# A change to a kernel

A Trainium2 kernel in raw Bass for eight cores. Each change is traced through the code before it is run; then its result is given, and at the end why.

## The inputs

From the reference program:

~~~python
D_MODEL = 1024
BATCH = 8
SEQ = 4096
DEPTH = 1
MIX_WIDTH = D_MODEL
ATT_HEAD_DIM = 64
ATT_HEADS = (MIX_WIDTH // 2) // ATT_HEAD_DIM
ATT_KV_HEADS = max(1, ATT_HEADS // 4)
ATT_GROUP = ATT_HEADS // ATT_KV_HEADS
ATT_SCALE = ATT_HEAD_DIM ** -0.5
WINDOW = 128
BLOCK = WINDOW
N_BUCKETS = 32
MAX_DISTANCE = 128
HG_DK = 128
HG_DV = 128
HG_HEADS = (MIX_WIDTH // 2) // HG_DV
CHUNK = 64
N_EXPERTS = 32
TOP_K = 4
D_FF = D_MODEL
SWIGLU_LIMIT = 7.0
SWIGLU_ALPHA = 1.702
EPS = 1e-5
ATT_Q = ATT_HEADS * ATT_HEAD_DIM
ATT_KV = ATT_KV_HEADS * ATT_HEAD_DIM
HG_K = HG_HEADS * HG_DK
HG_V = HG_HEADS * HG_DV
OUT_IN = ATT_Q + HG_V
IN_SIZES = (ATT_Q, ATT_KV, ATT_KV, HG_K, HG_K, HG_V, HG_V)
IN_COLS = sum(IN_SIZES)
IN_SPLITS = tuple(sum(IN_SIZES[:j + 1]) for j in range(len(IN_SIZES) - 1))
kernel_name = 'hymba_swa_sink_hgrn2_moe_adaln'
def setup_inputs(seed: int = 0) -> dict:
    key = jax.random.key(seed)
    ks = jax.random.split(key, 24)
    f32 = jnp.float32
    L = DEPTH
    def nrm(k, shape, scale):
        return scale * jax.random.normal(k, shape, f32)
    return {
        'x': nrm(ks[0], (BATCH, SEQ, D_MODEL), 1.0),
        'c': nrm(ks[1], (BATCH, D_MODEL), 1.0),
        'w_ada': nrm(ks[2], (L, D_MODEL, 6 * D_MODEL), 0.5 * D_MODEL ** -0.5),
        'b_ada': nrm(ks[3], (L, 6 * D_MODEL), 0.02),
        'g_mix': 1.0 + nrm(ks[4], (L, D_MODEL), 0.02),
        'w_in': nrm(ks[5], (L, D_MODEL, IN_COLS), D_MODEL ** -0.5),
        'b_in': nrm(ks[6], (L, IN_COLS), 0.02),
        'attn_sinks': nrm(ks[7], (L, ATT_HEADS), 0.5),
        'rel_bias': nrm(ks[8], (N_BUCKETS, ATT_HEADS), 0.5),
        'hg_lb': nrm(ks[9], (L + 1, HG_K), 1.0),
        'hg_norm_w': 1.0 + nrm(ks[10], (L, HG_DV), 0.02),
        'w_out': nrm(ks[11], (L, OUT_IN, D_MODEL), OUT_IN ** -0.5),
        'b_out': nrm(ks[12], (L, D_MODEL), 0.02),
        'g_ffn': 1.0 + nrm(ks[13], (L, D_MODEL), 0.02),
        'w_router': nrm(ks[14], (L, D_MODEL, N_EXPERTS), D_MODEL ** -0.5),
        'b_router': nrm(ks[15], (L, N_EXPERTS), 0.01),
        'w_gate_up': nrm(ks[16], (L, N_EXPERTS, D_MODEL, 2 * D_FF), D_MODEL ** -0.5),
        'b_gate_up': nrm(ks[17], (L, N_EXPERTS, 2 * D_FF), 0.02),
        'w_down': nrm(ks[18], (L, N_EXPERTS, D_FF, D_MODEL), D_FF ** -0.5),
        'b_down': nrm(ks[19], (L, N_EXPERTS, D_MODEL), 0.02),
        'g_final': 1.0 + nrm(ks[20], (D_MODEL,), 0.02),
    }
~~~

## The kernel

This version passes the check below. Parts that the changes do not touch are left out, as marked.

~~~python
import contextlib
import math
import numpy as np
import concourse.bass as bass
import concourse.mybir as mybir
from concourse.bass_utils import run_bass_kernel_spmd
F32 = mybir.dt.float32
BF16 = mybir.dt.bfloat16
AF = mybir.ActivationFunctionType
ALU = mybir.AluOpType
AX = mybir.AxisListType
D = 1024
NE = 32
EPS = 1e-5
ATT_SCALE = 64 ** -0.5
IN_COLS = 2816
NEG = -30000.0
PV_C, PV_GMIX, PV_GFFN, PV_BADA, PV_BIN, PV_BQ, PV_LB, PV_NW, PV_SINK, PV_BGU = 0, 8, 16, 24, 72, 94, 98, 106, 107, 111
NPV = PV_BGU + 512
TT = 256
STRIDE = 4096
NS = TT // 128
MAXT = 4 * 4096 // TT + NE // 2
# ... lines 24 to 27 left out
OP_NS = {"pe": 230, "act": 620, "dve": 700, "pool": 1270, "sp": 80}
LAT_NS = {"pe": 250, "act": 180, "dve": 120, "pool": 180, "sp": 0}
class Sched:
    STREAMS = ("pe", "act", "dve", "pool", "sp")
    def __init__(self):
        self.ops = {s: [] for s in self.STREAMS}
        self.last_write = {}
        self.readers = {}
        self.dma_counts = {}
        self.last_dma = {}
        self.recorded = []
    def add(self, stream, fn, r=(), w=(), dma=None, ns=None, lat=None, act_set=None):
# ... lines 40 to 44 left out
        op.stream, op.fn, op.dma, op.sig, op.tok = stream, fn, dma is not None, False, None
# ... lines 46 to 62 left out
        op.after = [d for d, raw in deps.values()]
# ... lines 64 to 68 left out
        for d, raw in deps.values():
            if d.dma or d.stream != stream or op.dma:
                need = True
            else:
                need = stream != "pe"
            if need:
                op.deps.append(d)
                d.sig = True
        for x in r:
            self.readers.setdefault(x, []).append(op)
        for x in w:
            self.last_write[x] = op
            self.readers[x] = []
        if op.dma:
            c = self.dma_counts.get(dma, 0) + 16
            self.dma_counts[dma] = c
            op.tok = (("dma", dma), c)
        self.ops[stream].append(op)
        return op
    def hop(self, op, user):
        if user.chain is op or (user.stream == op.stream == "pe"):
            return 0
        return op.lat
    def links(self):
        before = [sorted({d.n for d in op.after} | ({op.chain.n} if op.chain is not None else set())) for op in self.recorded]
        users = [[] for _ in before]
        for i, ids in enumerate(before):
            for d in ids:
                users[d].append(i)
        return before, users
    def place(self, before, after, hop, rank, sets):
# ... lines 100 to 107 left out
        for i, op in enumerate(ops):
            if left[i] == 0:
                ready[op.stream].append(i)
        while len(seq) < len(ops):
            best = None
            for s in self.STREAMS:
                t0 = free[s]
                for i in ready[s]:
                    start = max(t0, at[i])
                    if sets and s == "act" and ops[i].act_set is not None and ops[i].act_set != cur_set:
                        key = (start + 1300, rank[i], i, s)
                    else:
                        key = (start, rank[i], i, s)
                    if best is None or key < best:
# ... lines 122 to 129 left out
            ready[s].remove(i)
            seq.append(i)
            for u in after[i]:
                at[u] = max(at[u], end[i] + hop(i, u))
                left[u] -= 1
                if left[u] == 0:
                    ready[ops[u].stream].append(u)
        return seq, end
    def order(self, rounds):
        ops = self.recorded
        before, users = self.links()
        def hop(i, u):
            return self.hop(ops[i], ops[u])
        path = [0] * len(ops)
        for i in range(len(ops) - 1, -1, -1):
            path[i] = ops[i].ns + max([hop(i, u) + path[u] for u in users[i]], default=0)
        best = None
        rank = [-x for x in path]
        for r in range(rounds):
            seq, end = self.place(before, users, hop, rank, True)
            if best is None or max(end) < best[0]:
                best = (max(end), seq)
            if r + 1 < rounds:
                _, back = self.place(users, before, lambda i, u: hop(u, i), [-x for x in end], False)
                rank = [-x for x in back]
        self.ops = {s: [ops[i] for i in best[1] if ops[i].stream == s] for s in self.STREAMS}
        return best[0]
    def emit(self, nc, es, tag):
        for s in self.STREAMS:
            c = 0
            for op in self.ops[s]:
                if not op.dma and op.sig:
                    c += 1
                    op.tok = (("eng", s), c)
        keys = [("eng", s) for s in self.STREAMS] + [("dma", k) for k in self.dma_counts]
        sems = {}
        for k in keys:
            sems[k] = es.enter_context(nc.semaphore("%s_%s_%s" % (tag, k[0], k[1])))
        with nc.Block() as block:
            sched = self
            def run_stream(s, eng):
                waited = {}
                for op in sched.ops[s]:
                    need = {}
                    for d in op.deps:
                        k, v = d.tok
                        if k[0] == "dma" and k[1].startswith("T:"):
                            v = sched.dma_counts[k[1]]
                        if need.get(k, 0) < v:
                            need[k] = v
                    for k, v in need.items():
                        if waited.get(k, 0) < v:
                            eng.wait_ge(sems[k], v)
                            waited[k] = v
                    ins = op.fn(eng)
                    if op.dma:
                        ins.then_inc(sems[op.tok[0]], 16)
                    elif op.sig:
                        ins.then_inc(sems[op.tok[0]], 1)
                if s == "sp":
                    for k, c in sched.dma_counts.items():
                        if waited.get(("dma", k), 0) < c:
                            eng.wait_ge(sems[("dma", k)], c)
            @block.tensor
            def _(e):
                run_stream("pe", e)
            @block.scalar
            def _(e):
                run_stream("act", e)
            @block.vector
            def _(e):
                run_stream("dve", e)
            @block.gpsimd
            def _(e):
                run_stream("pool", e)
            @block.sync
            def _(e):
                run_stream("sp", e)
def moe(nc, keep, gt2bc, AB, pv, identb, cnt, pad, w_gu, w_dn, hs, ys):
    with contextlib.ExitStack() as es:
        def sb(name, shape, dt=F32):
            return es.enter_context(nc.sbuf_tensor(name, list(shape), dt))
        def sem(name):
            return keep.enter_context(nc.semaphore("m_" + name))
        NW = 3
        WG = [sb("WG%d" % i, [128, 8, 2 * D], BF16) for i in range(NW)]
        WD = [sb("WD%d" % i, [128, 8, D], BF16) for i in range(NW)]
        hrow = sb("hrow", [128, NS, D], BF16)
        hTm = sb("hTm", [128, 8, TT], BF16)
        aTm = sb("aTm", [128, 8, TT], BF16)
        GB = sb("GB", [128, 2, TT])
        UB = sb("UB", [128, 3, TT])
        SB_ = sb("SB", [128, 2, TT])
        XB = sb("XB", [128, 2, TT])
        Y = sb("Y", [128, NS, D])
        ZT = sb("ZT", [128, D], BF16)
        PG = [es.enter_context(nc.psum_tensor("pg%d" % i, [128, 512], F32)) for i in range(2)]
        PT = [es.enter_context(nc.psum_tensor("pt%d" % i, [128, 4, TT], BF16)) for i in range(2)]
        PD = [es.enter_context(nc.psum_tensor("pd%d" % i, [128, 512], F32)) for i in range(2 * NS)]
        zr, hld, hfree, hTr, tr_, gur, guf, gr, sgr, dv, actr, dr, yr, yst, wf = [
            sem(n) for n in ("zr", "hld", "hfree", "hTr", "tr", "gur", "guf", "gr", "sgr", "dv", "actr", "dr", "yr", "yst", "wf")]
        wl, wd, fl = [[sem("%s%d" % (n, i)) for i in range(NW + 1)] for n in ("wl", "wd", "fl")]
        def take(e, s, n=1):
            e.wait_ge(s, n).then_inc(s, -n)
        def free(e, v):
            h = v.val
            if isinstance(h, bass.RegisterHandles):
                h = h.handles[0]
            e.free_register(h)
        def each_tile(e, regs, ex, body):
            for reg, c in zip(regs, (NE + ex, 2 * NE + ex)):
                e.reg_load(reg, cnt[0:1, c:c + 1])
            with e.If_ne(regs[0], 0):
                with e.Fori(0, regs[0]) as i:
                    body(NS)
                free(e, i)
            e.end_ifs()
            with e.If_ne(regs[1], 0):
                body(1)
            e.end_ifs()
        def counts(e):
            return e.alloc_register("nfull"), e.alloc_register("nhalf")
        with nc.Block() as block:
            @block.sync
            def _(e):
                regs = counts(e)
                row = e.alloc_register("row")
                def load(ns):
                    w = ns * 128
                    take(e, hfree)
                    v = e.snap(row, min_val=0, max_val=NE * STRIDE - w)
                    e.dma_start(out=hrow[:, 0:ns, :], in_=hs[bass.DynSlice(v, w), :].rearrange("(s p) c -> p s c", p=128)).then_inc(hld, 16)
                    vc = e.get_value_cache()
                    free(e, vc.lookup(v * D))
                    free(e, vc.lookup(v * D * 2))
                    free(e, v)
                    e.reg_add(row, row, w)
                e.wait_ge(zr, 1)
                for ex in range(NE):
                    e.wait_ge(fl[ex % (NW + 1)], 16 * (ex // (NW + 1) + 1))
                    e.reg_mov(row, ex * STRIDE)
                    each_tile(e, regs, ex, load)
                take(e, hfree)
                e.dma_start(out=hrow[:, 0, :], in_=hs[0:128, :]).then_inc(hld, 16)
            def transposes(e):
                take(e, hld, 16)
                for sub in range(NS):
                    for kc in range(8):
                        ins = e.transpose(out=PT[kc // 4][:, kc % 4, sub * 128:(sub + 1) * 128], in_=hrow[:, sub, kc * 128:(kc + 1) * 128], identity=identb[:, :])
                ins.then_inc(tr_, 1)
            @block.tensor
            def _(e):
                regs = counts(e)
                e.wait_ge(zr, 1)
                transposes(e)
                for ex in range(NE):
                    W, WDs = WG[ex % NW], WD[ex % NW]
                    def body(ns):
                        w = ns * 128
                        take(e, hTr)
                        for c in range(8):
                            take(e, guf)
                            for gu in range(2):
                                for kc in range(8):
                                    ins = e.matmul(PG[c % 2][:, gu * w:(gu + 1) * w], lhsT=W[:, kc, c * 256 + gu:c * 256 + 256:2], rhs=hTm[:, kc, 0:w],
                                                   start=(kc == 0), stop=(kc == 7))
                            ins.then_inc(gur, 1)
                        transposes(e)
                        for kc in range(8):
                            take(e, actr)
                            for sub in range(ns):
                                for dh in range(2):
                                    ins = e.matmul(PD[sub * 2 + dh][:, :], lhsT=aTm[:, kc, sub * 128:(sub + 1) * 128],
                                                   rhs=WDs[:, kc, dh * 512:(dh + 1) * 512], start=(kc == 0), stop=(kc == 7))
                        ins.then_inc(dr, 1)
                    e.wait_ge(wl[ex % NW], 64 * (ex // NW + 1))
                    e.wait_ge(wd[ex % NW], 32 * (ex // NW + 1))
                    each_tile(e, regs, ex, body)
            def evict_T(e):
                take(e, tr_)
                for kc in range(8):
                    ins = e.activation(out=hTm[:, kc, :], in_=PT[kc // 4][:, kc % 4, :], func=AF.Identity,
                                       scale=AB[:, 16 + kc:17 + kc], bias=AB[:, 24 + kc:25 + kc])
                ins.then_inc(hTr, 1)
                e.sem_inc(hfree, 1)
            @block.scalar
            def _(e):
                regs = counts(e)
                row = e.alloc_register("yrow")
                e.reg_mov(row, 0)
                e.sem_inc(hfree, 1)
                evict_T(e)
                def body(ns):
                    w = ns * 128
                    for c in range(8):
                        take(e, gr)
                        e.activation(out=SB_[:, c % 2, 0:w], in_=GB[:, c % 2, 0:w], func=AF.Sigmoid, scale=1.702).then_inc(sgr, 1)
                    evict_T(e)
                    take(e, yr)
                    v = e.snap(row, min_val=0, max_val=MAXT * TT - w)
                    e.dma_start(out=ys[bass.DynSlice(v, w), :].rearrange("(s p) c -> p s c", p=128), in_=Y[:, 0:ns, :]).then_inc(yst, 16)
                    vc = e.get_value_cache()
                    free(e, vc.lookup(v * D))
                    free(e, vc.lookup(v * D * 4))
                    free(e, v)
                    e.reg_add(row, row, w)
                for ex in range(NE):
                    each_tile(e, regs, ex, body)
                e.wait_ge(yst, 16)
            @block.vector
            def _(e):
                regs = counts(e)
                e.sem_inc(guf, 2)
                e.sem_inc(yst, 16)
                for ex in range(NE):
                    def body(ns):
                        w = ns * 128
                        def mul_sig(c):
                            take(e, sgr)
                            e.tensor_tensor(out=XB[:, c % 2, 0:w], in0=GB[:, c % 2, 0:w], in1=SB_[:, c % 2, 0:w], op=ALU.mult).then_inc(dv, 1)
                        def act_out(c):
                            take(e, dv)
                            e.scalar_tensor_tensor(out=aTm[:, c, 0:w], in0=UB[:, c % 3, 0:w], scalar=8.0, in1=XB[:, c % 2, 0:w],
                                                   op0=ALU.min, op1=ALU.mult).then_inc(actr, 1)
                        for c in range(8):
                            bc = PV_BGU + ex * 16 + c * 2
                            if c >= 2:
                                act_out(c - 2)
                            take(e, gur)
                            e.tensor_scalar(GB[:, c % 2, 0:w], PG[c % 2][:, 0:w], pv[:, bc:bc + 1], 7.0, op0=ALU.add, op1=ALU.min).then_inc(gr, 1)
                            e.tensor_scalar(UB[:, c % 3, 0:w], PG[c % 2][:, w:2 * w], pv[:, bc + 1:bc + 2], -6.0, op0=ALU.add, op1=ALU.max).then_inc(guf, 1)
                            if c >= 1:
                                mul_sig(c - 1)
                        mul_sig(7)
                        act_out(6)
                        act_out(7)
                        take(e, yst, 16)
                        take(e, dr)
                        for sub in range(ns):
                            for dh in range(2):
                                ins = e.tensor_tensor(out=Y[:, sub, dh * 512:(dh + 1) * 512], in0=PD[sub * 2 + dh][:, :],
                                                      in1=gt2bc[:, dh * 512:(dh + 1) * 512], op=ALU.mult)
                        ins.then_inc(yr, 1)
                    each_tile(e, regs, ex, body)
                    e.sem_inc(wf, 1)
            @block.gpsimd
            def _(e):
                def load_w(ex):
                    b = ex % NW
                    for q in range(4):
                        e.dma_start(out=WG[b][:, 2 * q:2 * q + 2, :],
                                    in_=w_gu[ex, q * 256:(q + 1) * 256, :].rearrange("(k p) n -> p k n", p=128)).then_inc(wl[b], 16)
                    for q in range(2):
                        e.dma_start(out=WD[b][:, 4 * q:4 * q + 4, :],
                                    in_=w_dn[ex, q * 512:(q + 1) * 512, :].rearrange("(k p) n -> p k n", p=128)).then_inc(wd[b], 16)
                e.memset(hrow[:, 1, :], 0.0)
                e.memset(ZT[:, :], 0.0).then_inc(zr, 1)
                def fill(ex):
                    e.indirect_dma_start(out=hs, out_offset=bass.IndirectOffsetOnAxis(ap=pad[:, ex:ex + 1], axis=0),
                                         in_=ZT[:, :], in_offset=None).then_inc(fl[ex % (NW + 1)], 16)
                e.wait_ge(zr, 1)
                fill(0)
                for ex in range(NE):
                    if ex >= NW:
                        e.wait_ge(wf, ex - NW + 1)
                    load_w(ex)
                    if ex + 1 < NE:
                        fill(ex + 1)
def final(nc, keep, acc, ys, gfin, b_dn, cst, gt2bc, comb, W4a, IDa, POSa, adj, iota_e, out, SEQ):
    S = Sched()
    NB = 5
    NG = 5
    NT = SEQ // 128
    with contextlib.ExitStack() as es:
        def sb(name, shape, dt=F32):
            return es.enter_context(nc.sbuf_tensor(name, list(shape), dt))
        XF = sb("XF", [128, NB, D])
        G = sb("G", [128, NG * 4, D])
        OF = sb("OF", [128, 2, D])
        SQ = sb("SQf", [128, D], BF16)
        gfbc = sb("gfbc", [128, D])
        st = sb("st", [128, 3 * NB])
        OH = sb("OHf", [128, 4 * (NT - 1), NE])
        PF = sb("PF", [128, NT, 4])
        PI = sb("PI", [128, NT, 4], I32)
        bdn = sb("bdn", [32, D])
        idf = sb("idf", [128, 128])
        CT = sb("CTf", [32, 2, 128])
        PC = [es.enter_context(nc.psum_tensor("pc%d" % i, [128, 512], F32)) for i in range(2)]
        PF2 = [es.enter_context(nc.psum_tensor("pf%d" % i, [128, 512], F32)) for i in range(4)]
        S.add("sp", lambda e: e.dma_start(out=bdn[:, :], in_=b_dn), w=["bdn"], dma="bdn")
        S.add("sp", lambda e: e.dma_start(out=idf[:, :], in_=cst[:, 0:128]), w=["idf"], dma="idf")
        S.add("sp", lambda e: e.dma_start(out=gfbc[:, :], in_=gfin.partition_broadcast(128)), w=["gf"], dma="gf")
        def rows_of(t0, t1):
            n4 = 4 * (t1 - t0)
            oh = OH[:, 0:n4, :]
            ida, pf, pi, pos = [a[:, t0:t1, :].rearrange("p t k -> p (t k)") for a in (IDa, PF, PI, POSa)]
            pin = ["PI%d" % t for t in range(t0, t1)]
            S.add("dve", lambda e: e.tensor_tensor(out=oh, in0=iota_e.unsqueeze(1).to_broadcast([128, n4, NE]),
                                                   in1=ida.unsqueeze(2).to_broadcast([128, n4, NE]), op=ALU.is_equal), w=["OH"])
            S.add("dve", lambda e: e.tensor_tensor(out=oh, in0=oh, in1=adj[:, :].unsqueeze(1).to_broadcast([128, n4, NE]), op=ALU.mult),
                  r=["OH"], w=["OH"])
            S.add("dve", lambda e: e.tensor_reduce(out=pf, in_=oh, axis=AX.X, op=ALU.add), r=["OH"], w=["PF"])
            S.add("dve", lambda e: e.tensor_tensor(out=pi, in0=pf, in1=pos, op=ALU.add), r=["PF"], w=pin)
        def load(t):
            b = t % NB
            S.add("sp", lambda e: e.dma_start(out=XF[:, b, :], in_=acc[t * 128:(t + 1) * 128, :]), w=["X%d" % b], dma="x%d" % b)
        def gather(t):
            for k in range(4):
                gk = (t % NG) * 4 + k
                S.add("pool", lambda e, k=k, gk=gk: e.indirect_dma_start(out=G[:, gk, :], out_offset=None, in_=ys,
                                                                         in_offset=bass.IndirectOffsetOnAxis(ap=PI[:, t, k:k + 1], axis=0)),
                      r=["PI%d" % t], w=["G%d" % gk], dma="g%d" % gk)
        def bias(t):
            p = t % 2
            S.add("pe", lambda e: e.transpose(out=PC[p][0:32, 0:128], in_=comb[:, t, :], identity=idf[:, :]), r=["idf"], w=["pbc%d" % p])
            S.add("act", lambda e: e.copy(out=CT[:, p, :], in_=PC[p][0:32, 0:128]), r=["pbc%d" % p], w=["CT%d" % p])
            for dh in range(2):
                q = 2 * p + dh
                S.add("pe", lambda e, dh=dh, q=q: e.matmul(PF2[q][:, :], lhsT=CT[:, p, :], rhs=bdn[:, dh * 512:(dh + 1) * 512], start=True, stop=True),
                      r=["CT%d" % p, "bdn"], w=["pbf%d" % q])
# ... lines 451 to 465 left out
        def finish(t):
            b, o = t % NB, t % 2
            rstd = st[:, 3 * b + 2:3 * b + 3]
            S.add("dve", lambda e: e.scalar_tensor_tensor(out=OF[:, o, :], in0=XF[:, b, :], scalar=rstd, in1=gfbc[:, :], op0=ALU.mult, op1=ALU.mult),
                  r=["X%d" % b, "rt%d" % b, "gf"], w=["O%d" % o])
            S.add("act", lambda e: e.dma_start(out=out[t * 128:(t + 1) * 128, :], in_=OF[:, o, :]), r=["O%d" % o], w=["out%d" % t], dma="o%d" % o)
        rows_of(0, 1)
        rows_of(1, NT)
        S.add("dve", lambda e: e.tensor_tensor(out=bdn[:, :], in0=bdn[:, :], in1=gt2bc[0:32, :], op=ALU.mult), r=["bdn"], w=["bdn"])
        for t in range(min(NB, NT)):
            load(t)
# ... lines 477 to 489 left out
        finish(NT - 1)
        S.emit(nc, keep, "f")
def build(SEQ=4096):
    nc = bass.Bass("TRN2", target_bir_lowering=False)
    NGRP = SEQ // 1024
    def din(name, shape):
        return nc.dram_tensor(name, list(shape), F32, kind="ExternalInput").ap()
# ... lines 497 to 509 left out
    brt = din("brt", [1, NE])
    w_gu = din("w_gu", [NE, D, 2 * D])
    w_dn = din("w_dn", [NE, D, D])
    b_dn = din("b_dn", [NE, D])
    gfin = din("gfin", [1, D])
    out = nc.dram_tensor("out", [SEQ, D], F32, kind="ExternalOutput").ap()
    scr = nc.dram_tensor("scr", [8, 2, 256], F32, kind="Internal").ap()
    hs = nc.dram_tensor("hs", [NE * STRIDE, D], BF16, kind="Internal").ap()
    ys = nc.dram_tensor("ys", [MAXT * TT, D], F32, kind="Internal").ap()
    acc = nc.dram_tensor("acc", [SEQ, D], F32, kind="Internal").ap()
    S = Sched()
    lane_stack = []
    def A(stream, fn, r=(), w=(), dma=None, **kw):
        if lane_stack:
            lane_stack[-1].append((stream, fn, tuple(r), tuple(w), dma, kw))
        else:
            S.add(stream, fn, r=r, w=w, dma=dma, **kw)
    def record(*calls):
        lane_stack.append([])
        for f, *args in calls:
            f(*args)
        return lane_stack.pop()
    def weave(*lanes):
        lanes = [ln for ln in lanes if ln]
        pos = [0] * len(lanes)
        while True:
            live = [i for i in range(len(lanes)) if pos[i] < len(lanes[i])]
            if not live:
                break
            i = min(live, key=lambda j: pos[j] / len(lanes[j]))
            stream, fn, r, w, dm, kw = lanes[i][pos[i]]
            A(stream, fn, r=r, w=w, dma=dm, **kw)
            pos[i] += 1
    with contextlib.ExitStack() as keep, contextlib.ExitStack() as es:
        def sbk(name, shape, dt=F32):
            return keep.enter_context(nc.sbuf_tensor(name, list(shape), dt))
        def sb(name, shape, dt=F32):
            return es.enter_context(nc.sbuf_tensor(name, list(shape), dt))
        def psum(name, shape, dt=F32):
            return es.enter_context(nc.psum_tensor(name, list(shape), dt))
        NTOK = SEQ // 128
        NSL = SEQ // 512
        gt2bc = sbk("gt2bc", [128, D])
        pv = sbk("pv", [128, NPV])
        identb = sbk("identb", [128, 128], BF16)
        cnt = sbk("cnt", [1, 3 * NE], I32)
        W4a = sbk("W4a", [128, NTOK, 4])
        IDa = sbk("IDa", [128, NTOK, 4])
        POSa = sbk("POSa", [128, NTOK, 4])
        cst2t = sbk("cst2t", [128, 256])
        adj = sbk("adj", [128, NE])
        AB = sbk("AB", [128, 32])
        comb = sbk("comb", [128, NTOK, NE])
        pad = sbk("pad", [128, NE], I32)
        x1 = sb("x1", [128, 2, D])
        x3 = sb("x3", [128, 4, D])
        xn = sb("xn", [128, 2, D], BF16)
        hT = sb("hT", [128, 8, 512], BF16)
        hx = sb("hx", [128, 2, D], BF16)
        RING = 4
        ring = sb("ring", [128, RING, 8, 256], BF16)
        Wd = sb("Wd", [128, 8, D], BF16)
        HG = sb("HG", [128, 12, 512])
        G2 = sb("G2", [128, 9, 512])
        AT = sb("AT", [128, 2, 512])
        den = sb("den", [128, 2, 256])
        PTb = sb("PTb", [128, 4, 512], BF16)
        BS = sb("BS", [128, 7, 512], BF16)
        XSb = sb("XSb", [128, 4, 512], BF16)
        E = sb("E", [128, 2, 8, 128])
        xT = sb("xT", [128, 8, 128])
        rows = sb("rows", [1, D], BF16)
        bvb = sb("bvb", [128, 640])
        wr = sb("wr", [128, 8, NE])
        brbc = sb("brbc", [128, NE])
        ident32 = sb("ident32", [128, 128])
        maskb = sb("maskb", [128, 4, 128], BF16)
        sc0 = sb("sc0", [128, 512], BF16)
        utri = sb("utri", [128, 128], BF16)
        onesf = sb("onesf", [128, 128])
        onesb = sb("onesb", [128, 128], BF16)
        zt = sb("zt", [128, 128])
        modT = sb("modT", [128, 48])
        sm = sb("sm", [128, 40])
        relbt = sb("relbt", [32, 8])
        qT = sb("qT", [128, 4, 4, 128], BF16)
        kT = sb("kT", [128, 2, 640], BF16)
        vA = sb("vA", [128, 2, 5, 128], BF16)
        aT = sb("aT", [128, 4, 512], BF16)
        mTh = sb("mTh", [128, 4, 512], BF16)
        hiA = sb("hiA", [128, 2, 4, 512], BF16)
        KDT = sb("KDT", [128, 4, 128], BF16)
        state = sb("state", [128, 4, 128])
        ST = sb("ST", [128, 7, 128])
        statebf = sb("statebf", [128, 4, 128], BF16)
        SBF = sb("SBF", [128, 7, 128], BF16)
# ... lines 606 to 608 left out
        PB = [psum("pb%d" % i, [128, 512]) for i in range(7)]
        PBh = psum("pbh", [128, 1024], BF16)
        N0, N1, S0, AV, G0, G1, R0 = range(7)
        def pbn(i):
            return "pb%d" % i
        lbd, lb, oml, esink = sm[:, 8:12], sm[:, 12:16], sm[:, 16:20], sm[:, 20:24]
        def rings(n):
            c = [0]
            def nxt():
                c[0] += 1
                return (c[0] - 1) % n
            return nxt
        nb_next, gb_next, at_next, den_next, pt_next, ql_next, kl_next, xs_next, dq_next, e_next, eb_next, bc_next, w_next, qe_next = [
            rings(k) for k in (2, 2, 2, 2, 4, 2, 2, 4, 2, 2, 2, 1, RING, 2)]
        G2N = ["g2_%d" % i for i in range(9)]
        DQ0, E0, EB0, BC0, EK0, OS0 = 0, 2, 4, 6, 7, 8
        def dma(eng, out_, in_, r=(), w=(), key=None, **kw):
            A(eng, lambda e: e.dma_start(out=out_, in_=in_), r=r, w=w, dma=key, **kw)
        def v3(ap, c=4):
            return ap.rearrange("p (c q) -> p c q", c=c)
        def lowp(fn):
            def g(e):
                with nc.allow_low_precision("sum of masked terms with one non-zero, or small integers"):
                    return fn(e)
            return g
        def hg(i):
            return HG[:, i, :]
        def g2(i):
            return G2[:, i, :]
        HGN = ["hg%d" % i for i in range(12)]
        dma("sp", pv[:, :], pvec, w=["pv"], key="ld0", lat=14000)
        dma("sp", ident32[:, :], cst[:, 0:128], w=["id32"], key="ld1")
        dma("sp", g2(0), cst[:, 128:640], w=[G2N[0]], key="ld2")
# ... lines 642 to 647 left out
        dma("sp", bvb[:, :], rowsin[1:2, 0:640].partition_broadcast(128), w=["bvb"], key="ldp", lat=40000)
        A("pool", lambda e: e.memset(onesf[:, :], 1.0), w=["onesf"])
        A("pool", lambda e: e.memset(onesb[:, :], 1.0), w=["onesb"])
        A("pool", lambda e: e.memset(sc0[:, :], 1.0), w=["sc0"])
        A("pool", lambda e: e.memset(v3(sc0[:, :], 8)[:, :, 0:1], 0.0), r=["sc0"], w=["sc0"])
        A("pool", lambda e: e.memset(state[:, :, :], 0.0), w=["st%d" % h for h in range(4)])
        A("pool", lambda e: e.memset(statebf[:, :, :], 0.0), w=["sbf%d" % h for h in range(4)])
        A("pool", lambda e: e.memset(BS[:, :, :], 0.0), w=["bs%d" % i for i in range(7)])
        A("pool", lambda e: e.memset(zt[:, :], 0.0), w=["zt"])
        A("pool", lambda e: e.memset(selb[:, :, :], 0.0), w=["sel", "selsum"])
        A("dve", lambda e: e.tensor_copy(out=identb[:, :], in_=ident32[:, :]), r=["id32"], w=["identb"])
        A("dve", lambda e: e.tensor_copy(out=utri[:, :], in_=cst2t[:, 0:128]), r=["cst2"], w=["utri"])
        A("dve", lambda e: e.tensor_copy(out=maskb[:, :, :], in_=v3(g2(0))), r=[G2N[0]], w=["maskb"])
        bu_view = pv[:, PV_BGU:PV_BGU + 512].rearrange("p (q t) -> p q t", t=2)[:, :, 1:2]
        condR = G2[:, 3:5, :].rearrange("p a (b c) -> p (a b) c", c=128)
        for dup in range(2):
            A("act", lambda e, dup=dup: e.activation(out=condR[:, 4 * dup:4 * dup + 4, :],
                                                     in_=pv[:, PV_C + 4 * dup:PV_C + 4 * dup + 4].unsqueeze(2).to_broadcast([128, 4, 128]), func=AF.Silu),
              r=["pv"], w=[G2N[3 + dup]], act_set="silu")
        A("act", lambda e: e.activation(out=esink, in_=pv[:, PV_SINK:PV_SINK + 4], func=AF.Exp), r=["pv"], w=["esink"], act_set="ex")
        A("dve", lambda e: e.tensor_tensor(out=lbd, in0=pv[:, PV_LB:PV_LB + 4], in1=pv[:, PV_LB + 4:PV_LB + 8], op=ALU.subtract),
          r=["pv"], w=["lbd"])
        A("act", lambda e: e.activation(out=lb, in_=lbd, func=AF.Sigmoid), r=["lbd"], w=["lb"], act_set="sig")
        A("act", lambda e: e.activation(out=oml, in_=lbd, func=AF.Sigmoid, scale=-1.0), r=["lbd"], w=["oml"], act_set="sig")
        A("dve", lambda e: e.tensor_scalar(bu_view, bu_view, 1.0, None, op0=ALU.add), r=["pv"], w=["pv"])
        A("pe", lambda e: e.matmul(PB[S0][0:8, 0:510], lhsT=relbt[:, :], rhs=g2(1)[0:32, 0:510], start=True, stop=True),
          r=["relbt", G2N[1]], w=[pbn(S0)])
# ... lines 675 to 678 left out
        HIN = ["hiA0", "hiA1"]
# ... lines 680 to 691 left out
        dma("sp", gt1bc, bada[:, 2 * D:3 * D].partition_broadcast(128), w=[G2N[5], G2N[6]], key="bg1")
        dma("sp", gt2bc[:, :], bada[:, 5 * D:6 * D].partition_broadcast(128), w=["gt2bc"], key="bg2")
        ada_order = [1, 0, 2, 1, 0, 2, 1, 0, 2, 0, 2, 0]
        for wi in (1, 0, 2, 4, 3, 5):
            for hf in range(2):
# ... lines 697 to 699 left out
                elif nb_ == 1:
                    buf, bres = HG[:, 0:8, :], HGN[0:8]
                else:
                    buf, bres = Wd[:, :, :].rearrange("p a b -> p (a b)").bitcast(F32).rearrange("p (a b) -> p a b", b=512), ["Wd0", "Wd1"]
                c0 = wi * D + hf * 512
# ... lines 705 to 709 left out
                if wi in (2, 5):
                    dst, dn = (gt1bc, [G2N[5], G2N[6]]) if wi == 2 else (gt2bc[:, :], ["gt2bc"])
                    A("dve", lambda e, pb=pb, dst=dst, hf=hf: e.tensor_tensor(out=dst[:, hf * 512:(hf + 1) * 512], in0=PB[pb][:, :],
                                                                              in1=dst[:, hf * 512:(hf + 1) * 512], op=ALU.add),
                      r=[pbn(pb)] + dn, w=dn)
                else:
                    m0 = wi * 8 + hf * 4
                    A("dve", lambda e, pb=pb: e.tensor_tensor(out=v3(g2(7)), in0=v3(PB[pb][:, :]), in1=ident32[:, :].unsqueeze(1).to_broadcast([128, 4, 128]),
                                                              op=ALU.mult), r=[pbn(pb), "id32"], w=[G2N[7]])
                    A("dve", lambda e, m0=m0: e.tensor_reduce(out=modT[:, m0:m0 + 4], in_=v3(g2(7)), axis=AX.X, op=ALU.add), r=[G2N[7]], w=["mod%d" % wi])
            if wi not in (2, 5):
                A("dve", lambda e, wi=wi: e.tensor_tensor(out=modT[:, wi * 8:(wi + 1) * 8], in0=modT[:, wi * 8:(wi + 1) * 8],
                                                          in1=pv[:, PV_BADA + wi * 8:PV_BADA + (wi + 1) * 8], op=ALU.add),
                  r=["mod%d" % wi, "pv"], w=["mod%d" % wi], ns=150)
            if wi in (0, 3):
                dst, scw, gcol = (0, 1, PV_GMIX) if wi == 0 else (16, 4, PV_GFFN)
# ... lines 726 to 758 left out
        def stats(xt, xres, junk, jres, col, tag):
            c0 = sm[:, col:col + 1]
            A("act", lambda e: e.activation(out=junk, in_=xt, func=AF.Square, accum_out=c0), r=xres, w=jres + ["ss" + tag], ns=1250)
            A("act", lambda e: e.activation(out=c0, in_=c0, func=AF.Ln, scale=1.0 / D, bias=EPS), r=["ss" + tag], w=["ss" + tag], ns=200, act_set="ex")
            A("act", lambda e: e.activation(out=c0, in_=c0, func=AF.Exp, scale=-0.5), r=["ss" + tag], w=["ss" + tag], ns=200, act_set="ex")
            return c0
        def load_w(blk):
            k = w_next()
            dma("pool", ring[:, k, :, :], w_in[:, blk * 256:(blk + 1) * 256].rearrange("(kc p) n -> p kc n", p=128), w=["ring%d" % k], key="ring%d" % k, lat=6000)
            return k
        def fm(k, c0, pb):
            for kc in range(8):
                A("pe", lambda e, kc=kc: e.matmul(PB[pb][:, :], lhsT=ring[:, k, kc, c0:c0 + 128], rhs=hT[:, kc, :], start=(kc == 0), stop=(kc == 7)),
                  r=["ring%d" % k] + ["hT%d" % t for t in range(2)], w=[pbn(pb)])
        def nbank():
            return (N0, N1)[nb_next()]
        def gbank():
            return (G0, G1)[gb_next()]
# ... lines 777 to 895 left out
        def halves(ap, BL):
            q = ap.rearrange("p (n j) -> p n j", j=BL)
            return q[:, :, BL // 2:BL], q[:, :, 0:BL // 2]
        def hgrn(s, h):
            p = s % 2
            slot = h
            QF, GS, SG = hg(slot), hg(4 + slot), hg(8 + slot)
# ... lines 903 to 930 left out
            for l, (BL, off) in enumerate(((8, 0), (16, 8), (32, 16), (64, 32))):
# ... lines 932 to 944 left out
                else:
                    A("act", lambda e, dq=dq, ee=ee, BL=BL: e.activation(out=halves(g2(ee), BL)[0], in_=halves(g2(dq), BL)[0], func=AF.Exp),
                      r=[G2N[dq]], w=[G2N[ee] + "u", G2N[ee]], ns=420, act_set="ex")
                    A("act", lambda e, dq=dq, ee=ee, BL=BL: e.activation(out=halves(g2(ee), BL)[1], in_=halves(g2(dq), BL)[1], func=AF.Exp, scale=-1.0),
                      r=[G2N[dq]], w=[G2N[ee] + "d", G2N[ee]], ns=420, act_set="ex")
                    A("pool", lambda e, ee=ee, ql=ql, BL=BL: e.tensor_tensor(out=halves(BS[:, ql, :], BL)[0], in0=halves(QF, BL)[0], in1=halves(g2(ee), BL)[0], op=ALU.mult),
                      r=[QFn, G2N[ee]], w=["bs%d" % ql], ns=700)
                    A("dve", lambda e, ee=ee, kl=kl, BL=BL: e.tensor_tensor(out=halves(BS[:, kl, :], BL)[1], in0=halves(SG, BL)[1], in1=halves(g2(ee), BL)[1], op=ALU.mult),
# ... lines 953 to 958 left out
                xs = xs_next()
                xss.append(xs)
                A("dve", lambda e, pb=pb, l=l, xs=xs: e.tensor_tensor(out=v3(XSb[:, xs, :]), in0=v3(PB[pb][:, :]), in1=maskb[:, l, :].unsqueeze(1).to_broadcast([128, 4, 128]),
                                                                    op=ALU.mult), r=[pbn(pb), "maskb"], w=["xs%d" % xs])
            b0, b1 = gbank(), gbank()
            for c in range(8):
                i, hh = divmod(c, 2)
                pb = b0 if hh == 0 else b1
                A("pe", lambda e, i=i, hh=hh, pb=pb: e.matmul(PB[pb][:, i * 128:(i + 1) * 128], lhsT=KDT[hh * 64:(hh + 1) * 64, i, :],
                                                              rhs=hv[hh * 64:(hh + 1) * 64, i, :], start=True, stop=True),
                  r=["KDT", hn], w=[pbn(pb)], ns=100)
            for c in range(8):
                i, hh = divmod(c, 2)
                pb = b0 if hh == 0 else b1
                src, sn = (state[:, h, :], "st%d" % h) if c == 0 else (ST[:, c - 1, :], "ST%d" % (c - 1))
                dst, dn = (state[:, h, :], "st%d" % h) if c == 7 else (ST[:, c, :], "ST%d" % c)
                A("dve", lambda e, src=src, dst=dst, c=c, i=i, pb=pb: e.scalar_tensor_tensor(out=dst, in0=src, scalar=EB[:, c * 64 + 63:c * 64 + 64],
                                                                                            in1=PB[pb][:, i * 128:(i + 1) * 128], op0=ALU.mult, op1=ALU.add),
# ... lines 977 to 979 left out
            for i in range(4):
# ... lines 981 to 984 left out
                for hh in range(2):
                    c = 2 * i + hh
                    lhs, ln = (statebf[:, h, :], "sbf%d" % h) if c == 0 else (SBF[:, c - 1, :], "SBF")
                    A("pe", lambda e, i=i, hh=hh, c=c, lhs=lhs, pb=pb: e.matmul(PB[pb][:, i * 128 + hh * 64:i * 128 + (hh + 1) * 64], lhsT=lhs,
                                                                             rhs=QE[:, c * 64:(c + 1) * 64], start=False, stop=(hh == 1)),
# ... lines 990 to 996 left out
            A("act", lambda e: e.activation(out=OS, in_=OS, func=AF.Exp, scale=-0.5), r=[OSn], w=[OSn], act_set="ex")
            A("dve", lambda e, pb=pb: e.scalar_tensor_tensor(out=OS, in0=PB[pb][:, :], scalar=pv[:, PV_NW:PV_NW + 1], in1=OS, op0=ALU.mult, op1=ALU.mult),
              r=[pbn(pb), "pv", OSn], w=[OSn], ns=750)
            A("pool", lambda e: e.tensor_tensor(out=mTh[:, h, :], in0=OS, in1=GS, op=ALU.mult), r=[OSn, GSn], w=["mTh%d" % h], ns=1400)
        def outproj(s):
            for i in range(4):
                t = s * 4 + i
                dma("sp", x3[:, i, :], x[t * 128:(t + 1) * 128, :], w=["x3_%d" % i], key="xb%d" % i)
                for dh in range(2):
                    pb = nbank()
                    mms = [(aT[:, c, i * 128:(i + 1) * 128], Wd[:, c, dh * 512:(dh + 1) * 512], ["aT", "Wd0"]) for c in range(4)]
                    mms += [(mTh[:, h, i * 128:(i + 1) * 128], Wd[:, 4 + h, dh * 512:(dh + 1) * 512], ["mTh%d" % h, "Wd1"]) for h in range(4)]
                    mms += [(onesb[0:1, :], rows[0:1, dh * 512:(dh + 1) * 512], ["onesb", "rows0"])]
                    for n_, (l_, r_, res) in enumerate(mms):
                        A("pe", lambda e, l_=l_, r_=r_, pb=pb, st_=(n_ == 0), sp_=(n_ == len(mms) - 1): e.matmul(PB[pb][:, :], lhsT=l_, rhs=r_, start=st_, stop=sp_),
                          r=res, w=[pbn(pb)])
                    A("dve", lambda e, pb=pb, dh=dh, i=i: e.tensor_tensor(out=x3[:, i, dh * 512:(dh + 1) * 512], in0=PB[pb][:, :],
                                                                       in1=x3[:, i, dh * 512:(dh + 1) * 512], op=ALU.add),
                      r=[pbn(pb), "x3_%d" % i], w=["x3_%d" % i])
                dma("sp", acc[t * 128:(t + 1) * 128, :], x3[:, i, :], r=["x3_%d" % i], w=["acc%d" % t], key="ac%d" % i)
        LG, M8, NM, SMC, EX = rt[:, 0:32], rt[:, 32:40], rt[:, 40:41], rt[:, 41:42], rt[:, 44:48]
        OH, OW, RK = rt[:, 64:192], rt[:, 192:320], rt[:, 320:352]
        I8, POSI = iu[:, 0:8], iu[:, 8:12]
        iota_e, ebase = cst2t[:, 128:160], cst2t[:, 160:192]
        def ke(ap):
            return ap.rearrange("p (k e) -> p k e", k=4)
        def ek(ap):
            return ap.rearrange("p (k e) -> p e k", k=4)
        def overk(ap):
            return ap.unsqueeze(1).to_broadcast([128, 4, NE])
        def overe(ap):
            return ap.unsqueeze(2).to_broadcast([128, 4, NE])
        def router(t):
# ... lines 1030 to 1067 left out
            for k in range(4):
                A("pool", lambda e, k=k: e.indirect_dma_start(
                    out=hs, out_offset=bass.IndirectOffsetOnAxis(ap=POSI[:, k:k + 1], axis=0), in_=hx[:, b, :], in_offset=None),
                  r=[hxn, "POSI"], w=["hs_%d_%d" % (t, k)], dma="hx%d" % b, ns=1150)
        def routers(s):
            for i in range(4):
                router(s * 4 + i)
        def zeros(s):
            nz = (MAXT - 4 * SEQ // TT) // (NSL - 4)
            for j in range(4 * SEQ // TT + (s - 2) * nz, 4 * SEQ // TT + (s - 1) * nz):
                for q in range(NS):
                    dma("sp", ys[j * TT + q * 128:j * TT + (q + 1) * 128, :].rearrange("p (a c) -> p a c", c=128),
                        zt[:, :].unsqueeze(1).to_broadcast([128, 8, 128]), r=["zt", "kTm%d" % (s % 2)], key="zy%d" % s)
        def heads(s):
            for h in range(4):
                hgrn(s, h)
        norm_in(0)
        qkv(0)
        inproj(0, 0)
        late_setup()
        for s in range(NSL):
            lane_i = [(inproj, s, 1), (attention, s)]
            if s + 1 < NSL:
                lane_i += [(norm_in, s + 1), (qkv, s + 1), (inproj, s + 1, 0)]
            lane_r = [(zeros, s)] if 2 <= s < NSL - 2 else []
            if s > 0:
                lane_r += [(routers, s - 1)]
            weave(record((heads, s)), record(*lane_i), record(*lane_r))
            outproj(s)
        routers(NSL - 1)
        A("pe", lambda e: e.matmul(PB[R0][:, 0:NE], lhsT=onesb[:, :], rhs=selb[:, 1, :], start=True, stop=True), r=["onesb", "selsum"], w=[pbn(R0)])
        CN, NB, NH, NT, CU, P0, P1 = [x1[:, 1, j * NE:(j + 1) * NE] for j in range(7)]
        prow, spare = cst2t[:, 224:225], x1[:, 1, 7 * NE:7 * NE + 1]
        q3 = x1[:, 0, :].rearrange("p (e j) -> p e j", j=32)
        A("dve", lambda e: e.tensor_copy(out=CN, in_=PB[R0][:, 0:NE]), r=[pbn(R0)], w=["x1_1"])
        A("dve", lambda e: e.tensor_tensor(out=q3, in0=CN.unsqueeze(2).to_broadcast([128, NE, 32]),
                                           in1=cst2t[:, 192:224].unsqueeze(1).to_broadcast([128, NE, 32]), op=ALU.is_gt),
          r=["x1_1", "cst2"], w=["x1_0"])
        A("dve", lambda e: e.tensor_reduce(out=NT, in_=q3, axis=AX.X, op=ALU.add), r=["x1_0"], w=["x1_1"])
        A("dve", lambda e: e.tensor_reduce(out=NB, in_=q3[:, :, 1:32:2], axis=AX.X, op=ALU.add), r=["x1_0"], w=["x1_1"])
        A("dve", lambda e: e.scalar_tensor_tensor(out=NH, in0=NB, scalar=-2.0, in1=NT, op0=ALU.mult, op1=ALU.add), r=["x1_1"], w=["x1_1"])
        A("dve", lambda e: e.tensor_copy(out=cnt[:, :], in_=x1[0:1, 1, 0:3 * NE]), r=["x1_1"], w=["cnt"])
        A("dve", lambda e: e.tensor_tensor_scan(out=CU, data0=onesf[:, 0:NE], data1=NT, initial=0.0, op0=ALU.mult, op1=ALU.add),
          r=["x1_1", "onesf"], w=["x1_1"])
        A("dve", lambda e: e.tensor_tensor(out=CU, in0=CU, in1=NT, op=ALU.subtract), r=["x1_1"], w=["x1_1"])
        A("dve", lambda e: e.scalar_tensor_tensor(out=adj[:, :], in0=CU, scalar=128.0, in1=ebase, op0=ALU.mult, op1=ALU.subtract),
          r=["x1_1", "cst2"], w=["adj"])
        A("dve", lambda e: e.tensor_scalar(P1, CN, 4096.0, 4096.0, op0=ALU.is_lt, op1=ALU.mult), r=["x1_1"], w=["x1_1"])
        A("dve", lambda e: e.scalar_tensor_tensor(out=P1, in0=P1, scalar=-1.0, in1=ebase, op0=ALU.add, op1=ALU.add), r=["x1_1", "cst2"], w=["x1_1"])
        A("dve", lambda e: e.tensor_reduce(out=spare, in_=P1, axis=AX.X, op=ALU.max), r=["x1_1"], w=["x1_1"])
        A("dve", lambda e: e.tensor_scalar(P0, CN, prow, None, op0=ALU.add), r=["x1_1", "cst2"], w=["x1_1"])
        A("dve", lambda e: e.tensor_scalar(P1, P0, 4096.0, None, op0=ALU.is_lt), r=["x1_1"], w=["x1_1"])
        A("dve", lambda e: e.tensor_tensor(out=P0, in0=P0, in1=ebase, op=ALU.add), r=["x1_1", "cst2"], w=["x1_1"])
        A("dve", lambda e: e.tensor_scalar(P0, P0, spare, None, op0=ALU.subtract), r=["x1_1"], w=["x1_1"])
        A("dve", lambda e: e.tensor_tensor(out=P0, in0=P0, in1=P1, op=ALU.mult), r=["x1_1"], w=["x1_1"])
        A("dve", lambda e: e.tensor_scalar(pad[:, :], P0, spare, None, op0=ALU.add), r=["x1_1"], w=["pad"])
        S.order(12)
        S.emit(nc, keep, "a")
        es.close()
        moe(nc, keep, gt2bc, AB, pv, identb, cnt, pad, w_gu, w_dn, hs, ys)
        final(nc, keep, acc, ys, gfin, b_dn, cst, gt2bc, comb, W4a, IDa, POSa, adj, iota_e, out, SEQ)
    return nc
def _t5_bucket(dist):
    n = np.maximum(dist, 0)
    nf = np.maximum(n, 1).astype(np.float32)
    large = 16 + (np.log(nf / np.float32(16)) / np.float32(math.log(128 / 16)) * np.float32(16)).astype(np.int32)
    large = np.minimum(large, 31)
    return np.where(n < 16, n, large)
def _static_tables():
    oh = np.zeros((32, 2, 255), np.float32)
    neg = np.zeros((8, 2, 255), np.float32)
    for u in range(255):
        if u <= 127:
            oh[_t5_bucket(np.array(u)), 1, u] = 1.0
            neg[:, 0, u] = NEG
        else:
            oh[_t5_bucket(np.array(u - 127)), 0, u] = 1.0
            neg[:, 1, u] = NEG
    cst = np.zeros((128, 768), np.float32)
    cst[:, 640:768] = np.eye(128, dtype=np.float32)[::-1]
    cst[:, 0:128] = np.eye(128, dtype=np.float32)
    s = np.arange(128)[:, None]
    t = np.arange(128)[None, :]
    cst[:, 128:256] = ((s // 8 == t // 8) & (t >= s)).astype(np.float32)
    for li, BL in enumerate((16, 32, 64)):
        cst[:, 256 + li * 128:384 + li * 128] = ((s // BL == t // BL) & (t % BL >= BL // 2) & (s % BL < BL // 2)).astype(np.float32)
    cst2 = np.zeros((128, 256), np.float32)
# ... lines 1155 to 1178 left out
_NC_CACHE = {}
def run(inputs, SEQ=4096, cores=8):
# ... lines 1181 to 1192 left out
    shared = dict(
        w_ada=f(inputs["w_ada"])[0], w_in=w_in, bada=f(inputs["b_ada"]), rowsin=rowsin, relb=f(inputs["rel_bias"]), ohb=oh, negb=neg, cst=cst, cst2=cst2,
        w_out=f(inputs["w_out"])[0], w_router=f(inputs["w_router"])[0], brt=f(inputs["b_router"]).reshape(1, NE),
        w_gu=f(inputs["w_gate_up"])[0], w_dn=f(inputs["w_down"])[0], b_dn=f(inputs["b_down"])[0], gfin=f(inputs["g_final"]).reshape(1, D))
    in_maps = []
    for b in range(cores):
        m = dict(shared)
        m["x"] = np.ascontiguousarray(x[b, :SEQ])
        m["pvec"] = _pack_pvec(b, f(inputs["c"]), f(inputs["g_mix"]), f(inputs["b_ada"]), b_in, f(inputs["g_ffn"]), f(inputs["hg_lb"]),
                               f(inputs["hg_norm_w"]), f(inputs["attn_sinks"]), f(inputs["b_gate_up"]))
        in_maps.append(m)
    if SEQ not in _NC_CACHE:
        _NC_CACHE[SEQ] = build(SEQ)
    res = run_bass_kernel_spmd(_NC_CACHE[SEQ], in_maps, core_ids=list(range(cores)))
    return res
def kernel(**inputs):
    res = run(inputs, SEQ=4096, cores=8)
    return np.stack([np.asarray(r["out"], dtype=np.float32) for r in res.results], axis=0)
~~~

## The check

Each version is built for the chip and then run in the instruction-level simulator with its race detector on. The run must end, and the outputs must be finite and agree with the reference within bounds. A version can fail by a data race, a semaphore race, a deadlock, NaN or inf, wrong values, a read of memory that it has not written, or a refusal by the build. The simulator fills memory that was never written with NaN and refuses most reads of bytes that still belong to an earlier tile.

## Change 1, to the kernel above

~~~diff
--- before.py
+++ after.py
@@ -205,15 +205,18 @@
             @block.sync
             def _(e):
                 run_stream("sp", e)
-def moe(nc, keep, gt2bc, AB, pv, identb, cnt, pad, w_gu, w_dn, hs, ys):
+def moe(nc, keep, WG0, WD0, gt2bc, AB, pv, identb, cnt, pad, w_gu, w_dn, hs, ys):
     with contextlib.ExitStack() as es:
         def sb(name, shape, dt=F32):
             return es.enter_context(nc.sbuf_tensor(name, list(shape), dt))
         def sem(name):
             return keep.enter_context(nc.semaphore("m_" + name))
         NW = 3
-        WG = [sb("WG%d" % i, [128, 8, 2 * D], BF16) for i in range(NW)]
-        WD = [sb("WD%d" % i, [128, 8, D], BF16) for i in range(NW)]
+        WG = [WG0]
+        WD = [WD0]
+        for i in range(1, NW):
+            WG.append(sb("WG%d" % i, [128, 8, 2 * D], BF16))
+            WD.append(sb("WD%d" % i, [128, 8, D], BF16))
         hrow = sb("hrow", [128, NS, D], BF16)
         hTm = sb("hTm", [128, 8, TT], BF16)
         aTm = sb("aTm", [128, 8, TT], BF16)
@@ -302,8 +305,10 @@
                                     ins = e.matmul(PD[sub * 2 + dh][:, :], lhsT=aTm[:, kc, sub * 128:(sub + 1) * 128],
                                                    rhs=WDs[:, kc, dh * 512:(dh + 1) * 512], start=(kc == 0), stop=(kc == 7))
                         ins.then_inc(dr, 1)
-                    e.wait_ge(wl[ex % NW], 64 * (ex // NW + 1))
-                    e.wait_ge(wd[ex % NW], 32 * (ex // NW + 1))
+                    loads = ex // NW + (1 if ex % NW else 0)
+                    if loads:
+                        e.wait_ge(wl[ex % NW], 64 * loads)
+                        e.wait_ge(wd[ex % NW], 32 * loads)
                     each_tile(e, regs, ex, body)
             def evict_T(e):
                 take(e, tr_)
@@ -392,7 +397,8 @@
                 for ex in range(NE):
                     if ex >= NW:
                         e.wait_ge(wf, ex - NW + 1)
-                    load_w(ex)
+                    if ex:
+                        load_w(ex)
                     if ex + 1 < NE:
                         fill(ex + 1)
 def final(nc, keep, acc, ys, gfin, b_dn, cst, gt2bc, comb, W4a, IDa, POSa, adj, iota_e, out, SEQ):
@@ -561,15 +567,18 @@
         AB = sbk("AB", [128, 32])
         comb = sbk("comb", [128, NTOK, NE])
         pad = sbk("pad", [128, NE], I32)
+        WG0 = sbk("WG0", [128, 8, 2 * D], BF16)
+        WD0 = sbk("WD0", [128, 8, D], BF16)
+        flat = WG0[:, :, :].rearrange("p a b -> p (a b)")
+        HG = flat[:, 0:12288].bitcast(F32).rearrange("p (a b) -> p a b", b=512)
+        hT = flat[:, 12288:16384].rearrange("p (a b) -> p a b", b=512)
+        ring = WD0[:, :, :].rearrange("p a b -> p (a b)").rearrange("p (r a b) -> p r a b", a=8, b=256)
         x1 = sb("x1", [128, 2, D])
         x3 = sb("x3", [128, 4, D])
         xn = sb("xn", [128, 2, D], BF16)
-        hT = sb("hT", [128, 8, 512], BF16)
         hx = sb("hx", [128, 2, D], BF16)
         RING = 4
-        ring = sb("ring", [128, RING, 8, 256], BF16)
         Wd = sb("Wd", [128, 8, D], BF16)
-        HG = sb("HG", [128, 12, 512])
         G2 = sb("G2", [128, 9, 512])
         AT = sb("AT", [128, 2, 512])
         den = sb("den", [128, 2, 256])
@@ -1095,6 +1104,12 @@
             weave(record((heads, s)), record(*lane_i), record(*lane_r))
             outproj(s)
         routers(NSL - 1)
+        for q in range(4):
+            dma("pool", WG0[:, 2 * q:2 * q + 2, :], w_gu[0, q * 256:(q + 1) * 256, :].rearrange("(k p) n -> p k n", p=128),
+                w=HGN[4 * q:4 * q + 4] if q < 3 else ["hT0", "hT1"], key="wg%d" % q)
+        for q in range(2):
+            dma("pool", WD0[:, 4 * q:4 * q + 4, :], w_dn[0, q * 512:(q + 1) * 512, :].rearrange("(k p) n -> p k n", p=128),
+                w=["ring%d" % (2 * q), "ring%d" % (2 * q + 1)], key="wd%d" % q)
         A("pe", lambda e: e.matmul(PB[R0][:, 0:NE], lhsT=onesb[:, :], rhs=selb[:, 1, :], start=True, stop=True), r=["onesb", "selsum"], w=[pbn(R0)])
         CN, NB, NH, NT, CU, P0, P1 = [x1[:, 1, j * NE:(j + 1) * NE] for j in range(7)]
         prow, spare = cst2t[:, 224:225], x1[:, 1, 7 * NE:7 * NE + 1]
@@ -1124,7 +1139,7 @@
         S.order(12)
         S.emit(nc, keep, "a")
         es.close()
-        moe(nc, keep, gt2bc, AB, pv, identb, cnt, pad, w_gu, w_dn, hs, ys)
+        moe(nc, keep, WG0, WD0, gt2bc, AB, pv, identb, cnt, pad, w_gu, w_dn, hs, ys)
         final(nc, keep, acc, ys, gfin, b_dn, cst, gt2bc, comb, W4a, IDa, POSa, adj, iota_e, out, SEQ)
     return nc
 def _t5_bucket(dist):
~~~

### Trace

**Step 1. The diff, hunk by hunk.**
- `moe` signature: takes `WG0`, `WD0`.
- `moe` buffers: slot 0 of `WG`/`WD` is passed in; slots 1 and 2 are still allocated by `sb`.
- PE in `moe`: the waits on `wl`, `wd` use `loads = ex // NW + (1 if ex % NW else 0)` and are skipped at 0.
- gpsimd in `moe`: `load_w(0)` is dropped.
- `build` buffers: `WG0`, `WD0` are allocated in `keep`; `HG` and `hT` become views of `WG0`, `ring` a view of `WD0`.
- After `routers(NSL - 1)`: six pool DMAs bring in expert 0, keys `wg0..3`, `wd0..1`.
- The call of `moe` passes the two tensors.

**Step 2. Do the views tile the new tensors?** `WG0` has 8 × 2048 = 16384 bf16 per partition, 32768 bytes. `HG` takes elements 0 to 12287, which are 24576 bytes, or 6144 fp32 = 12 × 512. `hT` takes 12288 to 16383, which are 4096 = 8 × 512. `WD0` has 8192 elements; `ring` needs 4 × 8 × 256 = 8192. The fp32 view starts at element 0 of the row, so it keeps 4-byte alignment provided the tensor does. Partitions remain dim 0. `bitcast` on a view after `rearrange` is already used for `Wd`; here it is applied to a slice of the row with an even row length (16384) and an even run (12288), so both halve exactly. The shapes agree.

**Step 3. Do the resource names cover the bytes of each DMA?** `WG0[:, 2q:2q+2, :]` is flat elements 4096q to 4096q+4095. One `HG` slot is 1024 bf16 elements, so q = 0 covers slots 0–3, q = 1 slots 4–7, q = 2 slots 8–11. The code gives `HGN[4 * q:4 * q + 4]`: the same sets. q = 3 covers 12288 to 16383, all of `hT`, with `["hT0", "hT1"]`, the two names that `fm` reads. `WD0[:, 4q:4q+4, :]` is elements 4096q to 4096q+4095; a ring slot is 2048 elements, so q = 0 covers slots 0, 1 and q = 1 covers 2, 3, as named.

**Step 4. Can a DMA overwrite a buffer still in use?** The six are recorded after every `heads`, `inproj` and `routers`, so all earlier readers and writers have been added. `add` clears `readers` on a write and keeps `last_write`, and `if d.dma or d.stream != stream or op.dma: need = True` turns each dependency of a DMA into a semaphore wait, same-stream Pool ones included. That matters for the last hgrn read, `in1=GS` on Pool, with `r=[OSn, GSn]`. `S.order` may move the DMAs earlier, but only after everything in `op.after`. How `deps` is collected, and the accesses inside `norm_in`, `late_setup` and most of `hgrn`, are left out; the printed users (`fm`, `load_w`, the ada buffer with `HGN[0:8]`) use exactly these names. An `hT` reader under another name would be unordered, but none is printed.

**Step 5. Are the DMAs legal?** The source is fp32 DRAM, the destination bf16 SBUF: a cast. The Trainium skill's DMA page allows a cast only from GpSimd, and the stream is `"pool"`. The access patterns are those of `load_w` with `ex = 0`: rows q·256 in 2 groups of 128, and q·512 in 4 groups. Same layout, so the expert 0 matmuls get the right weights.

**Step 6. Is the data there when PE reads it with no wait?** At ex = 0, `loads` = 0, so PE waits on neither semaphore. The data was written by phase "a". In `emit`, the sp stream runs over all of `dma_counts` and does `eng.wait_ge(sems[("dma", k)], c)`; for `wg0` that is 16, the full increment, which means landed. The block of phase "a" ends after that wait, and the block of `moe` opens afterwards. Data such as `hs`, scattered by Pool DMAs of phase "a", crosses by the same two means. The new keys are used once each, so no two DMAs in flight share a semaphore.

**Step 7. Counts of `wl` and `wd`.** Slot 0: loads at ex = 3, 6, …, 30. ex = 3: loads = 1, waits 64 and 32, produced by `load_w(3)`. ex = 6: 2, waits 128. ex = 30: 10, waits 640; ten loads done. Slot 1: ex = 1 gives 0 + 1 = 1, waits 64; ex = 4 gives 2, waits 128; ex = 31 gives 11, with loads 1, 4, …, 31 being eleven. Slot 2: ex = 2 gives 1; ex = 29 gives 10, with loads 2, 5, …, 29 being ten. Each wait asks for its own load and no more.

**Step 8. Is slot 0 reused too early?** `load_w(3)` follows `e.wait_ge(wf, 1)`. `wf` reaches 1 after DVE finishes expert 0, whose last tile took `dr`, incremented by the last PE matmul of that tile. So the reads of `WG0` and `WD0` have ended. An expert without tiles reads nothing.

**Step 9. What else hung on the removed load?** At ex = 0 gpsimd now runs `fill(0)`, then `fill(1)` at once. Earlier the `load_w(0)` between them carried no wait, so nothing was ordered by it. `fl[0]` and `fl[1]` are distinct, and `fill(4)`, the next on `fl[0]`, still comes after `wf` ≥ 1. PE's first `transposes` is guarded by `take(e, hld, 16)`, and its first matmul by `hTr` and `guf`; starting sooner skips none of those.

**Step 10. Space.** In the first phase 24576 + 8192 + 16384 = 49152 bytes left `es` and 49152 came into `keep`: no change. In `moe` likewise. In `final` it is growth, since the pair now outlives `moe`. Keep: 4096 + 2492 + 256 + 384 + 1536 + 1024 + 128 + 128 + 4096 + 128 = 14268, plus 49152 = 63420. `final`: `XF` 20480, `G` 81920, `OF` 8192, `SQ` 2048, `gfbc` 4096, `st` 60, `OH` 4·31·32·4 = 15872, `PF` and `PI` 1024, `bdn` 4096, `idf` 512, `CT` 1024: 139324. Together 202744 bytes. The Trainium skill's SBUF page gives about 208 KiB usable, 212992 bytes, so about 10 KiB remain. It fits, with padding.

**Step 11. Semaphores.** Six more in phase "a". `moe` holds 15 + 12 = 27, `final` 5 + 30 = 35. The full count for phase "a" cannot be formed from the printed lines, and printed keys are reused per slot.

**Step 12. Weighing.** No printed line leads to a failure. The riskiest new access is PE's read of `WG0` at ex = 0 without a wait; the sp drain over `dma_counts` at the end of phase "a" closes it. The remaining doubt is a left-out use of `HG`, `hT` or `ring` under another name, which would be a data race. The forecast is a pass.

Verdict before the run: it passes the check (chance of passing: 88 in 100).

### Result

The version passed the check. It also gave the right result on a Trainium2 chip.

## Why change 1 passed

A near version read memory that it had not written, or went out of bounds:

~~~text
RuntimeError: Attempt to read data for sbuf tensor WG0 (id: 61) accessed memory that's potentially conflicting with
  - WGf (line 570, 
~~~

From that version to this one:

~~~diff
--- before.py
+++ after.py
@@ -206,5 +206,5 @@
             def _(e):
                 run_stream("sp", e)
-def moe(nc, keep, gt2bc, AB, pv, identb, cnt, pad, w_gu, w_dn, hs, ys):
+def moe(nc, keep, WG0, WD0, gt2bc, AB, pv, identb, cnt, pad, w_gu, w_dn, hs, ys):
     with contextlib.ExitStack() as es:
         def sb(name, shape, dt=F32):
@@ -213,6 +213,6 @@
             return keep.enter_context(nc.semaphore("m_" + name))
         NW = 3
-        WG = [sb("WG0", [128, 8, 2 * D], BF16)]
-        WD = [sb("WD0", [128, 8, D], BF16)]
+        WG = [WG0]
+        WD = [WD0]
         for i in range(1, NW):
             WG.append(sb("WG%d" % i, [128, 8, 2 * D], BF16))
@@ -568,6 +568,6 @@
         comb = sbk("comb", [128, NTOK, NE])
         pad = sbk("pad", [128, NE], I32)
-        WG0 = es.enter_context(nc.sbuf_tensor("WGf", [128, 8, 2 * D], BF16))
-        WD0 = es.enter_context(nc.sbuf_tensor("WDf", [128, 8, D], BF16))
+        WG0 = sbk("WG0", [128, 8, 2 * D], BF16)
+        WD0 = sbk("WD0", [128, 8, D], BF16)
         flat = WG0[:, :, :].rearrange("p a b -> p (a b)")
         HG = flat[:, 0:12288].bitcast(F32).rearrange("p (a b) -> p a b", b=512)
@@ -1140,5 +1140,5 @@
         S.emit(nc, keep, "a")
         es.close()
-        moe(nc, keep, gt2bc, AB, pv, identb, cnt, pad, w_gu, w_dn, hs, ys)
+        moe(nc, keep, WG0, WD0, gt2bc, AB, pv, identb, cnt, pad, w_gu, w_dn, hs, ys)
         final(nc, keep, acc, ys, gfin, b_dn, cst, gt2bc, comb, W4a, IDa, POSa, adj, iota_e, out, SEQ)
     return nc
~~~

The easiest place to break is the first read of `WG0` in `moe`. At `ex` = 0, `loads` is 0, so PE takes no `wl` or `wd` wait, and `if ex: load_w(ex)` writes nothing there. The only writer is the set of Pool DMAs recorded in `build`.

Two things keep this right, together with the end of phase "a"'s block, which comes after the sp wait and before the block of `moe` (step 6). `WG0 = sbk("WG0", ...)` and `WD0 = sbk("WD0", ...)` put the tensors in `keep`, which outlives `es.close()`, and `WG = [WG0]`, `WD = [WD0]` make `moe` read those same tensors. The sp stream's loop over `sched.dma_counts` waits for all 16 increments of each `wg` and `wd` key.

The near version wrote into "WGf" and "WDf", entered in `es`, then let `moe` allocate fresh tensors "WG0" and "WD0". Its message reports a read of `WG0` whose memory conflicts with `WGf`: the bytes still belong to the closed tensor. The reading instruction is not named; likely it is PE's first `lhsT=W[:, kc, ...]` at expert 0.

The deciding rule, that the simulator refuses most reads of bytes still held by another tensor, comes from the message and the stated check. Both near tensors were allocated first after the same `keep` set, so equal addresses are likely, and a chip might then read the right bytes; not run.

The trace in hindsight. The forecast was right. Step 6 decided the ordering: the sp drain lands the data before `moe` opens. Steps 3 and 7 hold on recount: the names match the bytes, and the waits ask for 10, 11 and 10 loads in slots 0, 1 and 2. Step 10's 202744 bytes also holds.

The ownership risk that broke the near version was never tested. Step 1 notes that the tensors sit in `keep` and that slot 0 is passed in, and step 10 counts the pair as outliving `moe`, but no step asks which tensor owns the bytes after `es.close()`.

Step 11 is false in "printed keys are reused per slot": `ld0`, `ld1`, `ld2`, `ldp`, `bg1` and `bg2` each name one printed load.

Step 4 rested on left-out lines; the pass settles its doubt about other names, and the build settles the semaphore total.

To carry over. When a load is moved ahead of a phase boundary, check that the reader uses the very tensor that was written and that its allocation outlives the closed stack, as well as that the full DMA count is awaited before the reader starts.
